# A change to a kernel

A Trainium2 kernel in raw Bass. Each change is traced through the code before it is run; then its result is given, and at the end why.

## The inputs

From the reference program:

~~~python
D_MODEL = 1024
BATCH = 1
SEQ = 256
DEPTH = 2
GRID_W = 64
CTX_LEN = 256
N_Q_HEADS = 8
N_KV_HEADS = 2
HEAD_DIM = 64
ATTN_WIDTH = N_Q_HEADS * HEAD_DIM
KV_WIDTH = N_KV_HEADS * HEAD_DIM
Q_BLOCK = 128
ROPE_THETA = 10000.0
POOL_WINDOWS = (2, 4, 8, 16)
N_POOL_GROUPS = 4
POOL_GROUP_DIM = 128
POOL_WIDTH = N_POOL_GROUPS * POOL_GROUP_DIM
MIX_IN_WIDTH = ATTN_WIDTH + 2 * KV_WIDTH + POOL_WIDTH
MIX_OUT_WIDTH = ATTN_WIDTH + POOL_WIDTH
CONV_WIDTH = D_MODEL
CONV_K = 3
N_EXPERTS = 16
EXPERT_FF = 1024
CAPACITY_FACTOR = 2
NORM_EPS = 1e-6
DEEPNORM_ALPHA = (2 * DEPTH) ** 0.25
DEEPNORM_BETA = (8 * DEPTH) ** -0.25
H_A = 8
NOPE = 64
ROPE_D = 32
V_A = 64
Q_LORA = 256
KV_LORA = 128
W_A = H_A * V_A
H_B = 8
HD_B = 64
W_B = H_B * HD_B
H_C = 8
HD_C = 64
W_C = H_C * HD_C
DECAY_LORA = 64
AAA_LORA = 64
MV_LORA = 32
SHIFT_COLS = 3 * W_C + DECAY_LORA + AAA_LORA
RWKV_DECAY_SCALE = 0.606531
GN_EPS = 64e-5
EPS = 1e-6
NEG_INF = -1e30
IN_COLS = sum(IN_SIZES)
def setup_inputs(seed=0):
    out = dict(first_inputs(seed))
    for name, value in second_inputs(seed + 1).items():
        if name != "x":
            out[name + "_2"] = value
    return out
def setup_inputs(seed=0):
    import zlib
    import numpy as np
    out = dict(_drawn_inputs(seed))
    spreads = {}
    factors = {'ctx': 8.0,
     'c_ctx': 3.175,
     'b_mod': 5.926,
     'q_norm_g': 8.0,
     'k_norm_g': 8.0,
     'pool_scale': 8.0,
     'mla_qa_g_2': 8.0,
     'mla_kva_g_2': 8.0,
     'mla_q_g_2': 8.0,
     'mla_knope_g_2': 8.0,
     'mla_krope_g_2': 8.0,
     'fox_q_g_2': 8.0,
     'fox_k_g_2': 8.0,
     'rwkv_k_k_2': 4.613,
     'rwkv_lnx_g_2': 6.202,
     'rwkv_lnx_b_2': 6.457}
    for name, (base, spread) in spreads.items():
        noise = np.random.default_rng([zlib.crc32(name.encode()), seed]).standard_normal(out[name].shape)
        drawn = base * np.exp(spread * noise) if base else spread * noise
        out[name] = __import__('jax').numpy.asarray(drawn.astype(out[name].dtype))
    for name, factor in factors.items():
        out[name] = (out[name] * factor).astype(out[name].dtype)
    return out
~~~

## The kernel

This version passes the check below. Parts that the changes do not touch are left out, as marked.

~~~python
from contextlib import ExitStack
import numpy as np
import concourse.bass as bass
from concourse import mybir
F32 = mybir.dt.float32
U32 = mybir.dt.uint32
ALU = mybir.AluOpType
ACT = mybir.ActivationFunctionType
AX_X = mybir.AxisListType.X
P = 128
T = 256
TT = T // P
D = 1024
KD = D // P
E = 16
CAP = 2 * T // E
EG = 4
NG = E // EG
HALF = 512
ALPHA = 4.0 ** 0.25
EPS = 1e-6
GN_EPS = 64e-5
RING = 4
WIDE = 8
# ... lines 25 to 30 stand in the diff
DECAY = 0.606531
NEG = -1e30
LEVELS = 6
H2 = 8
FILL_POINTS = ["open", "down", "lora", "kk_sum", "rk_sum", "tok"] + ["level"] * (LEVELS - 1) + [
    "w1", "gh", "y0", "move1", "move2", "read", "gn_mean", "gn_sum"]
FILL = dict(tok=6, level=3, w1=2, gh=2, y0=2, move1=1, move2=1, read=2, gn_mean=4)
FILLS = {(0, 0): dict(FILL, open=6, down=0, lora=5, kk_sum=15, rk_sum=8, gn_sum=27),
         (1, 0): dict(FILL, open=4, down=2, lora=11, kk_sum=14, rk_sum=8, gn_sum=22),
         (0, 1): dict(FILL, open=0, down=0, lora=6, kk_sum=15, rk_sum=8, gn_sum=32)}
FILLS[1, 1] = FILLS[0, 1]
BRANCHES = (2, 0, 1)
NORM_FILL = (0, 6, 6, 10, 4, 6, 8, 8, 16, 16, 16)
ATT_FILL = (6, 0) + (6, 5) * 6 + (6, 6) * 2
C_Q, C_KV, K_R, F_F, G_A, F_Q, F_K, F_V, G_B = 0, 256, 384, 416, 424, 936, 1448, 1960, 2472
SH, G_C, MG = 2984, 4648, 5160
def _put(parts, offsets, name, a):
    a = np.asarray(a, np.float32)
    a = a.reshape(a.shape[0], -1)
    full = np.zeros((P, a.shape[1]), np.float32)
    full[:a.shape[0]] = a
    offsets[name] = (sum(x.shape[1] for x in parts), a.shape[1])
    parts.append(full)
def common_tables():
    parts, at = [], {}
    _put(parts, at, "ident", np.eye(P))
# ... lines 57 to 65 left out
    parts, at = [], {}
# ... lines 67 to 88 left out
    parts, at = [], {}
# ... lines 90 to 108 left out
def second_rows(inp=None):
    parts, at = [], {}
    def row(name, a, n):
        a = np.zeros(n, np.float32) if a is None else np.asarray(a)
        _put(parts, at, name, np.repeat(a[None], P, 0))
    for layer in range(2):
        g = lambda n: None if inp is None else inp[n + "_2"][layer]
        turned = lambda x: None if x is None else np.concatenate([x[16:], x[:16]])
        q, k = g("mla_q_g"), g("mla_krope_g")
        q = None if q is None else q[64:]
# ... lines 119 to 123 left out
def param_columns(inp=None):
    f = (lambda n: inp[n]) if inp is not None else (lambda n: None)
    parts, at = [], {}
    def col(name, a, tiles, rows=P):
        a = np.zeros((tiles, rows), np.float32) if a is None else np.asarray(a).reshape(tiles, rows)
        _put(parts, at, name, a.T)
    def sub(a, *i):
        return None if a is None else np.asarray(a)[i]
    col("cond", None if inp is None else np.stack([f("c")[0], f("c_ctx")]), 2 * KD)
    for layer in range(2):
        b = sub(f("b_mod"), layer)
        for m in (0, 1, 3, 4):
            col(f"b_mod{layer}{m}", None if b is None else b[m * D:(m + 1) * D], KD)
        for n in ("ln_mix_g", "ln_mix_b"):
            col(f"{n}{layer}", sub(f(n), layer), KD)
    two = lambda a: None if a is None else np.tile(a, 2)
# ... lines 140 to 143 left out
    for layer in range(2):
# ... lines 145 to 148 left out
        gain = lambda x: None if x is None else np.concatenate([x[:64], np.ones(32, np.float32)])
# ... lines 150 to 158 left out
class Signal:
    def __init__(self, handle, marks):
        self.handle, self.marks, self.value, self.period = handle, marks, 0, 0
    def up(self, *key):
        self.value += 1
        self.marks[key] = self.value
        return self.handle, 1
    def again(self, *key):
        return self.handle, 1
    def at(self, *key):
        return self.handle, self.marks.get(key, 1)
    def turn(self, g, *key):
        return self.handle, g * self.marks.get("period", 1) + self.marks.get(key, 1)
# ... lines 172 to 178 left out
MOD_GROUPS = {"front": [(0, j) for j in range(4)],
# ... lines 180 to 192 left out
for _c in MOD_ORDER:
    _unit = next((q for q in MOD_QUADS if _c in q), [_c])
    if _unit not in MOD_UNITS:
        MOD_UNITS.append(_unit)
def weight_stream(w):
# ... lines 198 to 200 left out
    def add(key, src):
        order.append((key, src))
# ... lines 203 to 206 left out
    for layer in range(2):
# ... lines 208 to 223 left out
        for s in range(3 * KD * NG):
            add(("expert", layer, s), None)
    for layer in range(2):
# ... lines 227 to 233 left out
        def merge(b, j):
            a = MG + b * D + j * HALF
# ... lines 236 to 247 left out
        merge(1, 1)
        for b in BRANCHES:
            add(("proj", layer, b), rows(w[("w_pa_2", "w_pb_2", "w_pc_2")[b]][layer]))
        for j in range(2):
            add(("out", layer, j), rows(w["w_out_2"][layer][:, j * HALF:(j + 1) * HALF]))
    return order
def two_block_program(nc, w, out, cum_rows, marks, order):
    number = {key: n for n, (key, _) in enumerate(order)}
    widened = number[("mod", 1, 1)]
    narrowed = number[("in", 0, "rkv", 0)]
    place, arrived, occupant, latest = [], [], [], {}
    early, rounds = len(EARLY), 0
    wide = [s for s in range(WIDE) if s not in EARLY] + [EARLY[(widened + i) % early] for i in range(early)]
    for n, (key, _) in enumerate(order):
        if n < widened:
            place.append(EARLY[n % early])
        elif key[0] == "expert" and key[2] in (WIDE, WIDE + 1):
            place.append(key[2])
        elif key[0] == "expert" and key[2] == WIDE - 1:
            place.append(PIECED)
        elif n < narrowed:
            place.append(wide[rounds % WIDE])
            rounds += 1
        else:
            if n == narrowed:
                narrow = sorted(range(RING), key=lambda s: latest[s])
# ... lines 274 to 280 stand in the diff
        view[key] = shape
        starts.append(start)
        start += P * shape[0] * shape[1] if shape else 0
    tab_at, first_at, second_at, par_at = (f()[1] for f in (common_tables, first_tables, second_tables, param_columns))
    width = second_tables()[0].shape[1]
    second_at.update({k: (o + width, n) for k, (o, n) in second_rows()[1].items()})
    n_tab, n_first, n_second, n_par = (w[n].shape[1] for n in ("tables", "tables_first", "tables_second", "params"))
    with ExitStack() as ctx:
        def sb(name, cols, dt=F32):
            return ctx.enter_context(nc.sbuf_tensor(name, [P, cols], dt))
        ring = sb("ring", RING * SLOT)
        h_t = sb("h", TT * D)
        h = h_t[:, :].rearrange("p (a d) -> p a d", a=TT)
        ln_t = sb("ln", 2 * D)
        ln = ln_t[:, :].rearrange("p (a d) -> p a d", a=2)
        gate_t = sb("gate", 2 * D)
        gate = gate_t[:, :].rearrange("p (a d) -> p a d", a=2)
        tab = sb("tab", n_tab)
        tab2 = sb("tab2", max(n_first + 320, n_second + 1024))
        par = sb("par", n_par)
        small_t = sb("small", 1152)
        arena = sb("arena", ARENA)
        ps_t = ctx.enter_context(nc.psum_tensor("ps", [P, 8 * HALF], F32))
        def bank(b, n=HALF):
            return ps_t[:, b * HALF:b * HALF + n]
        def T1(name):
            o, n = tab_at[name]
            return tab[:, o:o + n]
        def T2(name, which=first_at):
# ... lines 310 to 329 left out
        def S(name):
            if name not in signals:
                handle = ctx.enter_context(nc.semaphore(name))
                signals[name] = Signal(handle, marks.setdefault(name, {}))
            return signals[name]
        landed = [ctx.enter_context(nc.semaphore(f"weights_landed{s}")) for s in range(WIDE + 3)]
        used = ctx.enter_context(nc.semaphore("weights_used"))
        EXTRA = 7840
        def room(n, cols):
            s = place[n]
            if s == WHOLE:
                return arena[:, 2048:2048 + cols]
            if s < RING:
                return ring[:, s * SLOT:s * SLOT + cols]
            return arena[:, EXTRA + (s - RING) * SLOT:EXTRA + (s - RING) * SLOT + cols]
        def halves_of(n):
            return (ln_t[:, 0:2 * D], tab2[:, 0:2 * D])
        def pieces_of(n):
            late = arena[:, 7168:7168 + HALF]
            return ((0, gate_t[:, 0:D]), (6 * HALF, arena[:, D:2 * D]), (2 * HALF, small_t[:, 0:HALF]), (4 * HALF, tab2[:, 2 * D:2 * D + HALF]),
# ... lines 350 to 353 left out
        def slot(key, *dims):
            k, n = view[key] or (EG, D)
            return room(number[key], k * n).rearrange("p (k n) -> p k n", k=k)
        def has_landed(key):
            n = number[key]
            return landed[place[n]], arrived[n]
        def consumed(key):
            return used, number[key] + 1
        loads = {}
        def loaded(name, n=1):
            if name not in loads:
                loads[name] = ctx.enter_context(nc.semaphore("loaded_" + name))
            return loads[name], 16 * n
# ... lines 367 to 380 left out
        ff = dict(xg=sc.take(1024, KD), hg=sc.take(1024), acc=sc.take(2048, TT), ht=sc.take(1024, KD), ye=sc.take(1024),
                  pick=sc.take(1024, TT), weighed=sc.take(256, TT), put_g=sc.take(256), vals=sc.take(32), ex=sc.take(32, TT),
                  st=sc.take(16))
        pn = dict(t=ff["acc"], st=sc.take(24, TT), mv=sc.take(4, TT), rs=sc.take(6, TT))
        assert sc.top <= EXTRA, sc.top
        ff.update(wk=Scratch().take(256), chosen=Scratch(256).take(256), rank=Scratch(512).take(256), ut=Scratch(4096).take(2048, KD))
# ... lines 387 to 418 left out
        s2 = dict(ht=sc.take(2048, KD), oc=sc.take(1024, 4))
# ... lines 420 to 425 left out
        xn_tok = arena[:, 4096:4096 + TT * D].rearrange("p (a d) -> p a d", a=TT)
# ... lines 427 to 438 left out
        rw.update(prod=sc.take(512, 2, 4), lev0=sc.take(512, 4, 2), wk=sc.take(1024, 4, 2), v_tok=sc.take(512, 4, 2),
# ... lines 440 to 450 left out
        at2 = dict(oa=oa, ob=gate_t[:, D:2 * D].rearrange("p (j t) -> p j t", j=4), cq=sc.take(512, 2), ckv=sc.take(256),
# ... lines 452 to 503 left out
        def filled_by(l, p, point):
            before = sum(FILLS[l, 0][x] for x in FILL_POINTS) if p else 0
            return (before + sum(FILLS[l, p][x] for x in FILL_POINTS[:point + 1])) // (2 * KD)
# ... lines 507 to 531 left out
        def _(sp):
            issue = list(range(len(order)))
            for layer in range(2):
                pieced = number[("expert", layer, WIDE - 1)]
                issue.remove(pieced + 3)
                issue.insert(issue.index(pieced), pieced + 3)
            for n in issue:
                key, shape = order[n]
                if occupant[n] is not None:
                    sp.wait_ge(used, occupant[n] + 1)
                elif n >= widened:
                    sp.wait_ge(*consumed(("mix_in", 2)))
                    sp.wait_ge(*S("norm_dve").at("out", ("first", 2)))
                if key[0] == "expert":
                    _, layer, s = key
                    src = w["experts"][layer][s // (3 * KD), s % (3 * KD)]
                    if place[n] == HALVED:
                        sp.wait_ge(*S("post_pool").at("h", layer, 1))
                        for i, part in enumerate(halves_of(n)):
                            sp.dma_start(part, src[:, i * 2 * D:(i + 1) * 2 * D]).then_inc(landed[HALVED], 16)
                    elif place[n] == PIECED:
                        sp.wait_ge(*consumed(("mix_out", layer, 1)))
                        sp.wait_ge(*S("post_dve").at("weighed", layer, 0, 1, 1))
                        for i, (first, part) in enumerate(pieces_of(n)):
                            if i == PIECES - 1 and layer == 0:
                                sp.wait_ge(*S("mod_pe").at("fold", *MOD_GROUPS["held"][0]))
                            sp.dma_start(part, src[:, first:first + part.shape[1]]).then_inc(landed[PIECED], 16)
# ... lines 559 to 565 stand in the diff
                    sp.dma_start(m0["ut"].rearrange("p k t -> p (k t)"), w["x_t"]).then_inc(loaded("x_t")[0], 16)
                c = shape[0] * shape[1]
                sp.dma_start(room(n, c), w["stream"][starts[n]:starts[n] + P * c].rearrange("(p c) -> p c", p=P)
                             ).then_inc(landed[place[n]], 16)
                if key == ("mix_in", 3):
                    sp.dma_start(m0["uc"].rearrange("p k t -> p (k t)"), w["ctx_t"]).then_inc(loaded("ctx_t")[0], 16)
                if key == ("mix_in", 1):
                    sp.dma_start(tab2[:, 0:n_first], w["tables_first"]).then_inc(loaded("tables_first")[0], 16)
            for a in range(TT):
                sp.wait_ge(*S("second_dve").at("residual", 1, a))
                sp.dma_start(out[0, a * P:(a + 1) * P], h[:, a]).then_inc(loaded("result")[0], 16)
            sp.wait_ge(*loaded("result", TT))
        @block.scalar
        def _(act):
            A = nc.scalar.activation
            act.dma_start(par[:, :], w["params"]).then_inc(loaded("params")[0], 16)
            def condition():
                act.wait_ge(*loaded("params"))
                o = par_at["cond"][0]
                A(md["sig"], par[:, o:o + 16], ACT.Sigmoid).then_inc(*S("mod_act").up("sigmoid"))
            def mod_part(l, j):
                if (l, j) != mod_unit((l, j))[-1]:
                    return
                act.wait_ge(*consumed(("mod", l, j)))
                if mod_before((l, j), 2):
                    act.wait_ge(*S("mod_pe").at("fold", *mod_before((l, j), 2)))
                A(parts[mod_half((l, j))], bank(mod_bank((l, j))), ACT.Copy).then_inc(*S("mod_act").up("part", l, j))
            def turned(name, dst, a, scale, bias):
                act.wait_ge(*S("turn_pe").at(name, a, 0))
                for k in range(4):
                    src = bank(4 + 2 * a)[:, k * P:(k + 1) * P]
                    if bias is None:
                        A(dst[:, k, a * P:(a + 1) * P], src, ACT.Copy, scale=scale(k)).then_inc(*S("turn_act").up(name, a, k))
                    else:
                        A(dst[:, k, a * P:(a + 1) * P], src, ACT.Identity, scale=scale(k), bias=bias(k)
# ... lines 601 to 663 left out
            def router_norm(l):
# ... lines 665 to 672 left out
                for a, half in ((0, 0), (0, 1), (1, 0)):
                    act.wait_ge(*Sp.at("turned", l, a, half))
                    A(ff["ut"][:, 4 * half:4 * half + 4, a * P:(a + 1) * P], bank(4 + 2 * a + half).rearrange("p (k n) -> p k n", k=4),
                      ACT.Copy).then_inc(*S("route_act").up("ut", l, a, half))
                deviation(1)
            def ffn(l):
                Sa, Sp, Sv = S("ffn_act"), S("ffn_pe"), S("ffn_dve")
                act.wait_ge(*Sv.at("neg_max", l))
                for a in range(TT):
                    A(ff["ex"][:, a], ff["ex"][:, a], ACT.Exp, bias=ff["st"][:, 2 + a:3 + a],
                      accum_out=ff["st"][:, 4 + a:5 + a]).then_inc(*Sa.up("ex", l, a))
# ... lines 684 to 686 left out
                Sx, Spx = S(f"expert{l}_act"), S(f"expert{l}_pe")
                base = number[("expert", l, 0)]
                Sx.open_loop()
                with act.Fori(0, NG) as g:
                    for k in range(1, KD, 2):
                        act.wait_ge(*Spx.turn(g, "gather", k))
                        A(ff["xg"][:, k], bank(6)[:, k // 2 * P:k // 2 * P + P], ACT.Identity, scale=modcol[:, l, 3, k, 0:1],
                          bias=modcol[:, l, 2, k, 0:1]).then_inc(*Sx.up("xg", k))
                    act.wait_ge(used, g * (3 * KD) + (base + KD))
                    A(ff["hg"], ps_t[:, 0:2 * HALF], ACT.Silu).then_inc(*Sx.up("silu"))
                    for b in range(2):
                        act.wait_ge(*Spx.turn(g, "turned", b))
                        A(ff["ht"][:, 4 * b:4 * b + 4], bank(6 + b).rearrange("p (k n) -> p k n", k=4), ACT.Copy
                          ).then_inc(*Sx.up("ht", b))
                Sx.close_loop(NG)
            def layer_norm(l, a):
# ... lines 703 to 708 left out
                A(st[:, 42 + a:43 + a], st[:, 40 + a:41 + a], ACT.Ln, scale=1.0 / D, bias=T1("eps")).then_inc(*Sa.up("log_ms", l, a))
                act.wait_ge(*Sa.at("log_ms", l, a))
                A(st[:, 44 + a:45 + a], st[:, 42 + a:43 + a], ACT.Exp, scale=-0.5).then_inc(*Sa.up("root", l, a))
            def layer_turn(l, a):
                turned(f"sec{l}", s2["ht"], a, lambda k: PC(f"norm_g{l}", k), None)
            def second(l):
# ... lines 715 to 721 left out
                for n in range(4):
# ... lines 723 to 726 left out
                    if n < 3:
                        src = ps_t[:, 2 * n * HALF:(2 * n + 2) * HALF].rearrange("p (j t) -> p j t", j=4)
                        A(s2["raw"][:, n % 2, :, 1:257], src, ACT.Copy).then_inc(*Sa.up("raw", l, n))
# ... lines 730 to 744 left out
            def fill_out(l, n):
                key, i, dst = fill_jobs(l)[n]
                act.wait_ge(*(consumed(key) if i else S("fill_pe").at(l, n)))
                src = bank(fill_bank(n)).rearrange("p (j t) -> p j t", j=2)
                if key[2] == "merge":
                    A(dst, src, ACT.Tanh, scale=0.5).then_inc(*S("fill_act").up(l, n))
                else:
                    A(dst, src, ACT.Silu).then_inc(*S("fill_act").up(l, n))
            def recurrence(l, p):
# ... lines 754 to 786 left out
                for i, (n, c) in enumerate((("v_tok", 0), ("bh_tok", 0), ("kh_tok", 0), ("wk", 64))):
# ... lines 788 to 798 left out
                A(rw["wk"][:, :, :, 0:64], bank(4).rearrange("p (r h n) -> p r h n", r=4, h=2), ACT.Copy).then_inc(*Sa.up("w1", *K))
# ... lines 800 to 821 left out
            def attention_parts(l):
# ... lines 823 to 834 left out
                def square(name, a):
                    u = (name, a)
                    act.wait_ge(*(Tp.at("made", l, *u) if name in "qk" else S("weave_act").at(l, 2 * (name == "fk") + a)))
                    before = {("q", 0): ("k", 1), ("q", 1): ("q", 0), ("fq", 0): ("q", 1), ("fk", 0): ("fq", 0), ("fk", 1): ("fq", 1)}.get(u)
                    if before:
                        act.wait_ge(*Tv.at("sum", l, *before))
                    if u == ("fq", 1):
                        act.wait_ge(*Tv.at("roped", l, 1))
                    src = made_in(name, a)
                    A(squares_of(name, a).rearrange("p (h n) -> p h n", h=H2), src, ACT.Square).then_inc(*Ta.up("square", l, *u))
# ... lines 845 to 941 left out
            act.dma_start(small_t[:, 0:512].rearrange("p (g d) -> p g d", g=4),
                          w["w_pool_grp"].rearrange("p (g d) -> p g d", g=4)).then_inc(loaded("small")[0], 16)
            act.wait_ge(*S("mod_dve").at("columns", 0, 1))
            for i, (n, x) in enumerate((("x_t", "ut"), ("ctx_t", "uc"))):
                act.wait_ge(*loaded(n))
# ... lines 947 to 949 left out
            act.dma_start(h_t[:, :], w["x"]).then_inc(loaded("x")[0], 16)
# ... lines 951 to 972 left out
        def _(pe):
            M = nc.tensor.matmul
            def mod_fold(l, j):
# ... lines 976 to 988 left out
                elif len(unit) == 4:
# ... lines 990 to 992 left out
                    if g == "front":
                        pe.wait_ge(*loaded("tables"))
# ... lines 995 to 1001 left out
                if summed and g != "held":
                    mm.then_inc(used, 1)
                else:
                    mm.then_inc(*S("mod_pe").up("fold", l, j))
            def mod_chunk(l, j, fold=True):
# ... lines 1007 to 1021 left out
                mm.then_inc(used, 1)
# ... lines 1023 to 1028 left out
            def turn(name, src, a, ready):
                pe.wait_ge(*ready(a))
                for k in range(KD):
                    mm = nc.tensor.transpose(bank(4 + 2 * a + k // 4)[:, k % 4 * P:k % 4 * P + P], src[:, a, k * P:(k + 1) * P],
# ... lines 1033 to 1053 left out
            def norm_swap(u, last, rows, n, swap, bufs):
                pe.wait_ge(*S("norm_dve").at("xn", u))
                if last is not None:
                    pe.wait_ge(*S("norm_dve").at("t2", last))
                M(bank(7)[0:rows, 0:n], swap, bufs["xn"][0:rows, 0:n], start=True, stop=True
                  ).then_inc(*S("norm_pe").up("swap", u))
            def mixer0():
# ... lines 1061 to 1064 left out
                for j in range(4):
# ... lines 1066 to 1070 left out
                    if j % 2:
                        mm.then_inc(used, 1)
# ... lines 1073 to 1075 left out
                pe.wait_ge(*loaded("tables_first"))
# ... lines 1077 to 1093 left out
                mm.then_inc(used, 1)
# ... lines 1095 to 1104 left out
                mm.then_inc(used, 1)
                mod_fold(*gate_chunks[0])
                mod_chunk(*gate_chunks[1], fold=False)
            def attention0():
# ... lines 1109 to 1129 left out
                for w_ in range(9):
# ... lines 1131 to 1145 left out
                    if w_ == 0:
                        pe.wait_ge(*loaded("small"))
# ... lines 1148 to 1183 left out
            def mix_out(l, mix):
                for a in range(TT):
                    for j in range(2):
# ... lines 1187 to 1196 left out
                        for i in range(KD):
# ... lines 1198 to 1203 left out
                            if l == 0 and i == 0 and a + j == 1:
                                mm.then_inc(used, 1)
                        if a:
                            mm.then_inc(used, 1)
# ... lines 1208 to 1212 left out
            def mixer1():
# ... lines 1214 to 1224 left out
                by_halves(0, slot(first), ut, 1).then_inc(used, 1)
                mod_fold(*early[0])
                for n, j in enumerate((2, 4, 3, 5, 0, 1)):
# ... lines 1228 to 1243 left out
                    mm.then_inc(used, 1)
# ... lines 1245 to 1249 left out
            def ffn(l):
# ... lines 1251 to 1253 left out
                for a in range(TT):
                    for half in range(2):
                        pe.wait_ge(*S("post_dve").at("sum", l, 0, a, half))
                        for k in range(4 * half, 4 * half + 4):
                            mm = nc.tensor.transpose(bank(4 + 2 * a + half)[:, k % 4 * P:k % 4 * P + P], t[:, a, k * P:(k + 1) * P],
                                                     T1("ident"))
                        mm.then_inc(*Sr.up("turned", l, a, half))
                for a in range(TT):
                    for half in range(2):
                        pe.wait_ge(*S("route_dve" if a and half else "route_act").at("ut", l, a, half))
                        for k in range(4 * half, 4 * half + 4):
                            mm = M(bank(a, E), ff["ut"][:, k, a * P:(a + 1) * P], rt["w"][:, k, 0:E], start=k == 0, stop=k == KD - 1)
                    mm.then_inc(*Sp.up("logits", l, a))
                if l == 0:
                    for c in MOD_GROUPS["held"]:
                        mod_fold(*c)
                pe.wait_ge(*Sv.at("share", l, 1))
                for a in range(TT):
                    mm = nc.tensor.transpose(bank(1)[0:E, a * P:(a + 1) * P], ff["ex"][:, a], T1("ident"))
                mm.then_inc(*Sp.up("shares", l))
                pe.wait_ge(*Sv.at("rank", l))
                for a in range(TT):
                    mm = nc.tensor.transpose(bank(3)[:, a * E:(a + 1) * E], ff["rank"][0:E, a * P:(a + 1) * P], T1("ident")[0:E, 0:E])
                mm.then_inc(*Sp.up("ranks", l))
                Sx, Sax, Svx = (S(f"expert{l}_{e}") for e in ("pe", "act", "dve"))
# ... lines 1279 to 1291 stand in the diff
                                   tile_position=(0, 32 * e))
                    return mm
                Sx.open_loop()
                for g in range(NG):
                    up = Sx.again if g else Sx.up
                    pe.wait_ge(*Sv.at("pick", l, min(g, 1)))
                    def gather(k):
                        for a in range(TT):
                            mm = M(bank(7 - k % 2)[:, k // 2 * P:k // 2 * P + P], h[:, a, k * P:(k + 1) * P], ff["pick"][:, a, g * P:(g + 1) * P],
                                   start=a == 0, stop=a == 1)
                        mm.then_inc(*up("gather", k))
                    if g == 0:
                        pe.wait_ge(*S("post_dve").at("h", l, 0, 0))
                        pe.wait_ge(*S("post_pool").at("h", l, 1))
                    gather(0)
                    gather(1)
                    for k in range(KD):
                        pe.wait_ge(*(Sax if k % 2 else Svx).turn(g, "xg", k))
                        products(0, ff["xg"], k, streamed(g, 0, k)).then_inc(used, 1)
                        if k + 2 < KD:
                            gather(k + 2)
                    pe.wait_ge(*Svx.turn(g, "weighed"))
                    for a in range(TT):
                        mm = nc.tensor.transpose(bank(4)[:, a * P:(a + 1) * P], ff["weighed"][:, a], T1("ident"))
                    mm.then_inc(*up("put"))
                    for k in range(KD):
                        products(2, ff["xg"], k, streamed(g, 1, k)).then_inc(used, 1)
                    for b in range(2):
                        pe.wait_ge(*Svx.turn(g, "hidden", b))
                        for i in range(4):
                            k = 4 * b + i
                            mm = nc.tensor.transpose(bank(6 + b)[:, i * P:(i + 1) * P], ff["hg"][:, k * P:(k + 1) * P],
                                                     T1("ident"))
                        mm.then_inc(*up("turned", b))
# ... lines 1326 to 1332 stand in the diff
                            if a == 0:
                                pe.wait_ge(*Svx.turn(g, "ye", half))
                            M(bank(2 * a + half), ff["put_g"][:, a * P:(a + 1) * P], ff["ye"][:, half * HALF:(half + 1) * HALF],
                              start=True, stop=True).then_inc(*up("y", a, half))
                Sx.close_loop(NG)
            def second(l):
                Sa, Sp, Sv = S("second_act"), S("second_pe"), S("second_dve")
                ht = s2["ht"]
                first = ("in", l, "rkv", 0)
                normed = lambda a: Sv.at("normed", l, a)
                turn(f"sec{l}", xn_tok, 0, normed)
                turned(f"sec{l}", 0)
                pe.wait_ge(*has_landed(first))
                by_halves(0, slot(first), ht, 0, range(3))
                turn(f"sec{l}", xn_tok, 1, normed)
                by_halves(0, slot(first), ht, 0, (3,))
                turned(f"sec{l}", 1)
                by_halves(0, slot(first), ht, 1).then_inc(used, 1)
                def tiles(key, banks, lhs0=0, n=4):
                    for i in range(n):
                        mm = project(bank(banks[i // 2])[:, i % 2 * T:i % 2 * T + T],
                                     lambda k: slot(key)[:, k, lhs0 + i * P:lhs0 + (i + 1) * P], lambda k: ht[:, k])
                    return mm
                for n in range(1, 3):
                    key = ("in", l, "rkv", n)
                    pe.wait_ge(*has_landed(key))
                    tiles(key, (2 * n, 2 * n + 1)).then_inc(used, 1)
                key = ("in", l, "lora")
                pe.wait_ge(*has_landed(key))
                tiles(key, (6,), n=1).then_inc(used, 1)
                pe.wait_ge(*loaded("small2", 3 * l + 3))
# ... lines 1364 to 1379 left out
                for p in range(2):
                    recurrence(l, p, lora, ht, filler)
                attention_parts(l)
            def fill_tiles(l):
                for n, (key, i, _) in enumerate(fill_jobs(l)):
# ... lines 1385 to 1388 left out
                    for x in range(2):
                        for k in range(KD):
                            c = (2 * i + x) * P
                            mm = M(bank(fill_bank(n))[:, x * T:x * T + T], slot(key)[:, k, c:c + P], s2["ht"][:, k],
                                   start=k == 0, stop=k == KD - 1)
                            if x and k == KD - 1:
                                if i:
                                    mm.then_inc(used, 1)
# ... lines 1397 to 1399 left out
            def weave_tiles(l):
                for n, (key, i, _) in enumerate(weave_jobs(l)):
# ... lines 1402 to 1404 left out
                    for x in range(2):
                        for k in range(KD):
                            if key[2] == "merge":
                                c = (2 * i + x) * P
                                mm = M(bank(fill_bank(n))[:, x * T:x * T + T], slot(key)[:, k, c:c + P], s2["ht"][:, k],
                                       start=k == 0, stop=k == KD - 1)
                            elif (x * KD + k) % 2 == 0:
                                kk = (x * KD + k) // 2
                                mm = M(bank(fill_bank(n)), s2["ht"][:, kk, i * P:(i + 1) * P], slot(key)[:, kk],
                                       start=kk == 0, stop=kk == KD - 1)
                            if (x, k) == ((1, KD - 1) if key[2] == "merge" else (1, KD - 2)):
                                if i:
                                    mm.then_inc(used, 1)
# ... lines 1418 to 1420 left out
            def recurrence(l, p, lora, ht, filler):
# ... lines 1422 to 1465 left out
                src = (lambda tt, jj: s2["rkv"][:, 2, 2 * p + jj, tt * P:(tt + 1) * P],
# ... lines 1467 to 1469 left out
                for i in range(4):
# ... lines 1471 to 1474 left out
                    for r, (jj, tt) in enumerate(pairs):
                        mm = nc.tensor.transpose(bank(4 + i % 2)[:, r * P:(r + 1) * P], src[i](tt, jj), T1("ident"))
# ... lines 1477 to 1481 left out
                inv, prod, wk, gh = rw["inv"], rw["prod"], rw["wk"], rw["gh"]
# ... lines 1483 to 1542 left out
                for hh in range(2):
                    pe.wait_ge(*Sv.at("inv", *K, LEVELS - 1, hh))
                    for r, rows in blocks(hh):
                        mm = M(bank(2 + hh)[rows, r * P:(r + 1) * P], inv[rows, hh, 1 - hh, r], wk[rows, r, hh], start=True, stop=True)
# ... lines 1547 to 1581 left out
                def latent(a):
# ... lines 1583 to 1587 left out
                    mm = project(bank(a)[:, 0:G_A], lambda k: ht[:, k, a * P:(a + 1) * P], lambda k: slot(key)[:, k])
                    if a:
                        mm.then_inc(used, 1)
# ... lines 1591 to 1625 left out
            def attention_parts(l):
# ... lines 1627 to 1679 left out
                M(sums[:, 8:16], T2("until", second_at), tk["gate"][:, 2, 8:16], start=False, stop=True).then_inc(used, 1)
# ... lines 1681 to 1689 left out
                for a in range(TT):
                    mm = M(bank(2 + a), at2["ckv"][:, a * P:(a + 1) * P], wkv[:, :, 64:P], start=True, stop=True)
                    mm.then_inc(*((used, 1) if a else Sp.up("values", l)))
# ... lines 1693 to 1710 left out
                for x, b in enumerate(BRANCHES):
# ... lines 1712 to 1721 left out
                    mm.then_inc(used, 1)
                for j in range(2):
                    pe.wait_ge(*has_landed(("out", l, j)))
                last = BRANCHES[2]
                for a in range(TT):
                    for j in range(2):
                        key = ("out", l, j)
                        for k in range(KD):
                            if a == 0 and j == 0 and k % 2 == 0:
                                pe.wait_ge(*Sv.at("merged", l, last, k // 2))
                            if a == 0 and k == 0:
                                pe.wait_ge(*Sv.at("merged", l, last, j))
                            mm = M(bank(2 * a + j), merged[:, k, a * P:(a + 1) * P], slot(key)[:, k], start=k == 0, stop=k == KD - 1)
                        if a:
                            mm.then_inc(used, 1)
# ... lines 1737 to 1799 left out
        def _(ve):
# ... lines 1801 to 1809 left out
            def mod_gate(l, j):
                if j % 6 == 4:
                    ve.wait_ge(*loaded(f"gate_bias{j // 6}", l + 1))
# ... lines 1813 to 1815 left out
            def mod_sum(l, j):
# ... lines 1817 to 1819 left out
                before = mod_before((l, j), 2)
                ve.wait_ge(*(consumed(("mod",) + before) if mod_place(before)[0] in MOD_KEPT else S("mod_pe").at("fold", *before)))
# ... lines 1822 to 1829 left out
            def mod_columns(l, group, *which):
                Sv = S("mod_dve")
                last = MOD_GROUPS[group][-1]
                ve.wait_ge(*(consumed(("mod",) + last) if group == "late" else S("mod_pe").at("fold", *last)))
# ... lines 1834 to 1839 left out
            def turned(name, dst, a, scale, bias):
                ve.wait_ge(*S("turn_pe").at(name, a, 1))
                for k in range(4, KD):
                    src = bank(5 + 2 * a)[:, k % 4 * P:k % 4 * P + P]
                    if bias is None:
                        V.tensor_scalar(dst[:, k, a * P:(a + 1) * P], src, scale(k), None, ALU.mult).then_inc(*S("turn_dve").up(name, a, k))
                    else:
                        V.tensor_scalar(dst[:, k, a * P:(a + 1) * P], src, scale(k), bias(k), ALU.mult, ALU.add
# ... lines 1848 to 1850 left out
            def norm(u, x, rows, n, gain, dst, bufs, rope=None, last_swap=None):
# ... lines 1852 to 1862 left out
                if last_swap is not None:
# ... lines 1864 to 1879 left out
            def mixer0():
                Sv = S("turn_dve")
                q2 = m0["q"].rearrange("p (u j) t -> p u (j t)", u=2)
                ve.wait_ge(*loaded("tables_first"))
# ... lines 1884 to 1937 left out
            def router_weights(l):
# ... lines 1939 to 1942 left out
                ve.wait_ge(*loaded("router", l + 1))
# ... lines 1944 to 1954 left out
            def router_norm(l, ready):
                Sv, Sr, Sa = S("post_dve"), S("route_dve"), S("post_act")
                ve.wait_ge(*S("route_pe").at("sum", l))
                V.scalar_tensor_tensor(out=rt["w"][:, :, 0:E], in0=bank(4, E).unsqueeze(1).to_broadcast([P, KD, E]), scalar=-1.0 / D,
                                       in1=rt["w"][:, :, 0:E], op0=ALU.mult, op1=ALU.add).then_inc(*Sr.up("centered", l))
                V.tensor_copy(rt["row"], bank(4, 2 * E)[:, E:2 * E]).then_inc(*Sr.up("row", l))
                ve.wait_ge(*loaded("ln", 4 * l + 2))
                if l == 0:
                    ve.wait_ge(*loaded("x"))
# ... lines 1964 to 1987 left out
                V.tensor_copy(ff["ut"][:, 4:KD, P:T], bank(7).rearrange("p (k n) -> p k n", k=4)).then_inc(*Sr.up("ut", l, 1, 1))
# ... lines 1989 to 1991 left out
                for a in range(TT):
                    ve.wait_ge(*S("ffn_pe").at("logits", l, a))
                    V.scalar_tensor_tensor(out=ff["ex"][:, a], in0=bank(a, E), scalar=pn["rs"][:, a, 1:2], in1=rt["row"],
                                           op0=ALU.mult, op1=ALU.add).then_inc(*S("ffn_dve").up("logits", l, a))
            def post_norm(l, part, ready, between):
                Sv = S("post_dve")
                ve.wait_ge(*loaded("ln", 2 * (2 * l + part) + 2))
# ... lines 1999 to 2060 left out
            def ffn(l):
                Sa, Sp, Sv = S("ffn_act"), S("ffn_pe"), S("ffn_dve")
                wk, vals, st = ff["wk"][0:E], ff["vals"][0:E], ff["st"]
                ve.wait_ge(*Sv.at("logits", l, 1))
                V.tensor_reduce(st[:, 0:2], ff["ex"], AX_X, ALU.max
# ... lines 2066 to 2073 left out
                for a in range(TT):
                    V.tensor_scalar(ff["ex"][:, a], ff["ex"][:, a], st[:, 6 + a:7 + a], None, ALU.mult
# ... lines 2076 to 2079 left out
                for r in range(4):
                    if r:
                        ve.wait_ge(*Sv.at("wk", l, r - 1))
                    m8, left = vals[:, 8 * r:8 * r + 8], wk if r else bank(1, T)[0:E]
                    V.max(m8, left).then_inc(*Sv.up("max8", l, r))
                    ve.wait_ge(*Sv.at("max8", l, r))
                    V.match_replace(wk, m8, left, -1.0).then_inc(*Sv.up("wk", l, r))
                ve.wait_ge(*Sv.at("wk", l, 3))
                chosen, rank = ff["chosen"][0:E], ff["rank"][0:E]
                V.tensor_scalar(chosen, wk, 0.0, None, ALU.is_lt).then_inc(*Sv.up("chosen", l))
# ... lines 2090 to 2095 left out
                def of_groups(ap, first, end):
                    return ap[:, :, first * EG:end * EG].unsqueeze(3).to_broadcast([P, TT, (end - first) * EG, CAP])
                def pick(first, end):
                    n = (end - first) * EG
                    V.tensor_tensor(ff["pick"][:, :, first * P:end * P].rearrange("p a (e s) -> p a e s", e=n),
                                    T2("slots").unsqueeze(1).unsqueeze(1).to_broadcast([P, TT, n, CAP]),
                                    of_groups(ranks, first, end), ALU.is_equal).then_inc(*Sv.up("pick", l, min(first, 1)))
                ve.wait_ge(*Sp.at("ranks", l))
                pick(0, 1)
                Sx, Sax, Spx = (S(f"expert{l}_{e}") for e in ("dve", "act", "pe"))
                base = number[("expert", l, 0)]
                Sx.open_loop()
                for g in range(NG):
                    up = Sx.again if g else Sx.up
                    for k in range(0, KD, 2):
                        if g == 0 and k == 4:
                            pick(1, NG)
                        ve.wait_ge(*Spx.turn(g, "gather", k))
                        V.tensor_scalar(ff["xg"][:, k], bank(7)[:, k // 2 * P:k // 2 * P + P], modcol[:, l, 3, k, 0:1],
                                        modcol[:, l, 2, k, 0:1], ALU.mult, ALU.add).then_inc(*up("xg", k))
                    if g == 0:
                        ve.wait_ge(used, base + KD)
                    if g == 1:
                        ve.wait_ge(*Sv.at("pick", l, 1))
                    V.tensor_tensor(ff["weighed"].rearrange("p a (e s) -> p a e s", e=EG),
                                    ff["pick"][:, :, g * P:(g + 1) * P].rearrange("p a (e s) -> p a e s", e=EG),
                                    of_groups(ff["ex"], g, g + 1), ALU.mult).then_inc(*up("weighed"))
                    ve.wait_ge(*Spx.turn(g, "put"))
                    V.tensor_copy(ff["put_g"], bank(4, T)).then_inc(*up("put"))
                    ve.wait_ge(used, g * (3 * KD) + (base + 2 * KD))
                    ve.wait_ge(*Sax.turn(g, "silu"))
# ... lines 2127 to 2134 stand in the diff
                        continue
                    for a in range(TT):
                        ve.wait_ge(*Spx.turn(g, "y", a, 1))
                        y = ps_t[:, 2 * a * HALF:(2 * a + 2) * HALF]
                        if g:
                            V.tensor_tensor(ff["acc"][:, a], y, ff["acc"][:, a], ALU.add).then_inc(*up("acc", a))
                        else:
                            V.scalar_tensor_tensor(out=ff["acc"][:, a], in0=h[:, a], scalar=ALPHA, in1=y, op0=ALU.mult, op1=ALU.add
                                                   ).then_inc(*up("acc", a))
                Sx.close_loop(NG)
            def layer_scale(l, a):
                ve.wait_ge(*S("second_act").at("root", l, a))
                V.tensor_scalar(xn_tok[:, a], h[:, a], at2["stat"][:, 44 + a:45 + a], None, ALU.mult
                                ).then_inc(*S("second_dve").up("normed", l, a))
            def layer_turn(l, a):
                turned(f"sec{l}", s2["ht"], a, lambda k: PC(f"norm_g{l}", k), None)
            def second(l):
                Sa, Sp, Sv = S("second_act"), S("second_pe"), S("second_dve")
                if l == 0:
                    layer_scale(l, 1)
                for i in range(2):
                    V.memset(s2["raw"][:, i, :, 0:1], 0.0).then_inc(*Sv.up("edge", l, i))
                layer_turn(l, 1)
                ve.wait_ge(*Sv.at("edge", l, 1))
                for n in range(4):
# ... lines 2160 to 2186 left out
            def recurrence(l, p):
# ... lines 2188 to 2212 left out
                V.tensor_tensor(rw["eLm"], rw["L"], rw["lw"], ALU.subtract).then_inc(*Sv.up("before", *K))
# ... lines 2214 to 2471 left out
            for i, (n, x) in enumerate((("x_t", "ut"), ("ctx_t", "uc"))):
                ve.wait_ge(*loaded(n))
# ... lines 2474 to 2480 left out
            summed = lambda l: lambda a, half: S(f"expert{l}_pe").turn(NG - 1, "y", a, half)
# ... lines 2482 to 2500 left out
        def _(po):
            G = nc.gpsimd
            def gate_bias(l, i):
# ... lines 2504 to 2506 left out
                po.dma_start(gate[:, i], w["b_mod"][l:l + 1, m * D:(m + 1) * D].to_broadcast([P, D])
                             ).then_inc(loaded(f"gate_bias{i}")[0], 16)
            def ln_params(l, part, last):
                if last is not None:
                    po.wait_ge(*last)
                for i, n in enumerate(("ln_mix_g", "ln_mix_b") if part == 0 else ("ln_ffn_g", "ln_ffn_b")):
                    po.dma_start(ln[:, i], w[n][l:l + 1, :].to_broadcast([P, D])).then_inc(loaded("ln")[0], 16)
            def router_norm(l):
                So = S("post_pool")
                po.wait_ge(*loaded("ln", 4 * l + 2))
# ... lines 2517 to 2520 left out
            def router(l):
                if l:
                    po.wait_ge(*S("route_dve").at("w", 0, 1))
                po.dma_start(small_t[:, 512:640], w["w_router"][l]).then_inc(loaded("router")[0], 16)
            def lora_weights(l):
                for dst, src in ((small_t[:, 0:512], w["rwkv_lora"][l]),
                                 (small_t[:, 512:640], w["rwkv_v_down_2"]),
                                 (small_t[0:32, 640:1152], w["rwkv_v_up_2"][0])):
                    po.dma_start(dst, src).then_inc(loaded("small2")[0], 16)
            def decays(l):
                Sv, Sd = S("att_dve"), S("decay_pool")
                po.wait_ge(*S("tok_dve").at("rows", l))
                po.dma_start(cum_rows[l], tk["rows"]).then_inc(loaded("cum_rows")[0], 16)
                if l == 0:
                    lora_weights(1)
                po.wait_ge(*loaded("cum_rows", l + 1))
                po.wait_ge(*S("tok_dve").at("sum", l, "fk", 1))
                po.wait_ge(*S("tok_pe").at("turned", l, "fk", 1))
                po.dma_start(at2["cum"], cum_rows[l:l + 1].to_broadcast([P, TT * H2, P])).then_inc(loaded("cum")[0], 16)
                po.wait_ge(*loaded("cum", l + 1))
# ... lines 2541 to 2553 left out
            def second(l):
                Sv, So = S("second_dve"), S("second_pool")
                if l == 0:
                    po.wait_ge(*consumed(("expert", 1, HALVED)))
                    po.dma_start(tab2[:, 0:n_second], w["tables_second"]).then_inc(loaded("tables_second")[0], 16)
# ... lines 2559 to 2594 left out
            po.wait_ge(*consumed(("expert", 0, WIDE - 1)))
            gate_bias(1, 0)
            ln_params(0, 1, consumed(("expert", 0, HALVED)))
# ... lines 2598 to 2601 left out
            ln_params(1, 1, consumed(("expert", 1, HALVED)))
            second(0)
            second(1)
def host_arrays(inp):
# ... lines 2606 to 2622 left out
    a["stream"] = np.concatenate([x.ravel() for _, x in order if x is not None])
    a["experts"] = np.empty((2, NG, 3, KD, P, EG, D), np.float32)
    for m, name in enumerate(("w_exp_gate", "w_exp_up", "w_exp_down")):
        a["experts"][:, :, m] = inp[name].reshape(2, NG, EG, KD, P, D).transpose(0, 1, 3, 4, 2, 5)
    a["experts"] = a["experts"].reshape(2, NG, 3 * KD, P, EG * D)
    return a, [(key, None if x is None else x.shape[1:]) for key, x in order]
def declare(nc, arrays):
    w = {n: nc.dram_tensor("in_" + n, arrays[n].shape, F32, kind="ExternalInput").ap() for n in INPUTS}
    cum_rows = nc.dram_tensor("cum_rows", (2, TT * H2, P), F32, kind="Internal").ap()
    return w, nc.dram_tensor("out_0", (1, T, D), F32, kind="ExternalOutput").ap(), cum_rows
# ... lines 2633 to 2643 left out
~~~

## The check

Each version is built for the chip and then run in the instruction-level simulator with its race detector on. The run must end, and the outputs must be finite and agree with the reference within bounds. A version can fail by a data race, a semaphore race, a deadlock, NaN or inf, wrong values, a read of memory that it has not written, or a refusal by the build. The simulator fills memory that was never written with NaN and refuses most reads of bytes that still belong to an earlier tile.

## Change 1, to the kernel above

~~~diff
--- before.py
+++ after.py
@@ -25,6 +25,7 @@
 EARLY = (0, 1, 2, 3, 6, 7)
 WHOLE, HALVED, PIECED = WIDE, WIDE + 1, WIDE + 2
 PIECES = 6
+LAST = 3 * KD * NG - 1
 ARENA = 24832
 SLOT = 8 * HALF
 CH = 64
@@ -274,7 +275,8 @@
             place.append(narrow[(n - narrowed) % RING])
         before = latest.get(place[n])
         occupant.append(before)
-        arrived.append((arrived[before] if before is not None else 0) + {HALVED: 32, PIECED: 16 * PIECES}.get(place[n], 16))
+        split = key[0] == "expert" and key[2] == LAST
+        arrived.append((arrived[before] if before is not None else 0) + (32 if split else {HALVED: 32, PIECED: 16 * PIECES}.get(place[n], 16)))
         latest[place[n]] = n
     view, starts, start = {}, [], 0
     for key, shape in order:
@@ -559,7 +561,12 @@
                     else:
                         if place[n] == WHOLE:
                             sp.wait_ge(*S("post_act").at("centered", layer))
-                        sp.dma_start(room(n, EG * D), src).then_inc(landed[place[n]], 16)
+                        if s == LAST:
+                            for f in range(2):
+                                cut = lambda x: x.rearrange("p (e f n) -> p e f n", e=EG, f=2)[:, :, f]
+                                sp.dma_start(cut(room(n, EG * D)), cut(src)).then_inc(landed[place[n]], 16)
+                        else:
+                            sp.dma_start(room(n, EG * D), src).then_inc(landed[place[n]], 16)
                     continue
                 if key == ("mix_in", 0):
                     sp.dma_start(tab[:, :], w["tables"]).then_inc(loaded("tables")[0], 16)
@@ -1279,13 +1286,16 @@
                 base = number[("expert", l, 0)]
                 def streamed(g, m, k):
                     i = base + (3 * g + m) * KD + k
-                    pe.wait_ge(landed[place[i]], arrived[i])
+                    pe.wait_ge(landed[place[i]], arrived[i] - (16 if i - base == LAST else 0))
                     if place[i] == PIECED:
                         return lambda e, f: piece_of(i, e * D + f * HALF)
                     parts_of = halves_of(i) if place[i] == HALVED else (room(i, EG * D)[:, 0:2 * D], room(i, EG * D)[:, 2 * D:])
                     return lambda e, f: parts_of[e // 2][:, e % 2 * D + f * HALF:e % 2 * D + (f + 1) * HALF]
-                def products(b, x, k, wk):
+                def products(b, x, k, wk, last=None):
                     for half in range(2):
+                        if last is not None and half:
+                            mm.then_inc(*S(f"tail{l}_pe").up("half"))
+                            pe.wait_ge(landed[place[last]], arrived[last])
                         for e in range(EG):
                             mm = M(bank(b + half)[32 * e:32 * e + 32], x[:, k, 32 * e:32 * e + 32],
                                    wk(e, half), start=k == 0, stop=k == KD - 1,
@@ -1326,7 +1336,7 @@
                     for k in range(KD):
                         if k % 4 == 0:
                             pe.wait_ge(*Sax.turn(g, "ht", k // 4))
-                        mm = products(4, ff["ht"], k, streamed(g, 2, k))
+                        mm = products(4, ff["ht"], k, streamed(g, 2, k), base + LAST if g == NG - 1 and k == KD - 1 else None)
                         mm.then_inc(used, 1)
                     for a in range(TT):
                         for half in range(2):
@@ -2127,8 +2137,11 @@
                     for b in range(2):
                         V.tensor_tensor(ff["hg"][:, b * HALF:(b + 1) * HALF], bank(2 + b), ff["hg"][:, b * HALF:(b + 1) * HALF],
                                         ALU.mult).then_inc(*up("hidden", b))
-                    ve.wait_ge(used, g * (3 * KD) + (base + 3 * KD))
                     for b in range(2):
+                        if g == NG - 1 and b == 0:
+                            ve.wait_ge(*S(f"tail{l}_pe").at("half"))
+                        else:
+                            ve.wait_ge(used, g * (3 * KD) + (base + 3 * KD))
                         V.tensor_tensor(ff["ye"][:, b * HALF:(b + 1) * HALF], bank(4 + b), gate[:, 1, b * HALF:(b + 1) * HALF], ALU.mult
                                         ).then_inc(*up("ye", b))
                     if g == NG - 1:
~~~

### Trace

1. The hunks in order.
   - Hunk 1 adds `LAST = 3 * KD * NG - 1`, which is 3·8·4−1 = 95.
   - Hunk 2 makes `arrived` grow by 32 for an expert entry with index 95.
   - Hunk 3 has SP load that entry with two DMAs. Each takes one `f` half of every expert row, and both increment `landed[place[n]]` by 16.
   - Hunk 4 has `streamed` wait for `arrived[i] - 16` on entry 95. It also gives `products` a `last` argument, which puts an increment of `tail{l}_pe` and a second wait on `landed` between the halves.
   - Hunk 5 passes `base + LAST` at g = 3, k = 7.
   - Hunk 6 has VectorE wait on `tail{l}_pe` for the first `ye` half at g = 3 (bank 4), and on `used` otherwise.

2. Placement of entry 95. `key[2]` is 95, so it is none of 7, 8 and 9. Expert entries lie between `widened` and `narrowed`, so the place comes from `wide[rounds % WIDE]`, one of slots 0 to 7. The split branch in SP is in the final `else`, which is reached because the place is neither HALVED nor PIECED. `place[n] == WHOLE` is false. The producer and the `arrived` table agree: two increments of 16, table growth 32. The next occupant of the slot adds its 16 to the new total, so later full waits remain consistent.

3. Shapes of the two DMAs. `room(n, EG * D)` is [128, 4096]. The rearrangement with e=4, f=2 leaves n = 512, and `[:, :, f]` gives [128, 4, 512] with an expert step of 1024 columns. `src` is [128, 4096] by `a["experts"].reshape(2, NG, 3 * KD, P, EG * D)` and is cut alike. Dim 0 steps partitions, the last dim is contiguous with 2 KiB runs, and the rest stay inside the row. For f=0 the columns are e·1024 to e·1024+511. The product lambda for half 0 reads `parts_of[e // 2][:, e % 2 * D + f * HALF: ...]`, the same columns. `cut` is used at once in the loop, so there is no late-binding fault. Bounds and coverage close.

4. Slot reuse. SP executes `sp.wait_ge(used, occupant[n] + 1)` before either DMA, so both writes follow the old occupant's matmuls. The next occupant waits for the `used` increment of entry 95. That increment comes from `mm.then_inc(used, 1)` on the last matmul of half 1, which follows both halves. Write-after-read is covered.

5. PE at g = 3, k = 7. `streamed(3, 2, 7)` has i = base + (9+2)·8 + 7 = base + 95, so the subtraction applies exactly there. Let V be the slot's semaphore value when the previous occupant had landed. Then `arrived[i]` is V+32, and the first wait is for V+16. Four matmuls for half 0 follow, reading the f=0 columns. The last carries `tail{l}_pe`, then PE waits for V+32, and four matmuls for half 1 follow. The full wait covers the second half.

6. Does V+16 prove that the f=0 DMA landed? SP issues both DMAs back to back:
   `for f in range(2): ... sp.dma_start(...).then_inc(landed[place[n]], 16)`
   There is no wait between them. Both can therefore be in flight on one semaphore. The Trainium skill's DMA page says that each participating SDMA engine contributes its own increment, that engines finish independently, and that completion is not FIFO per issuing engine. With 128 partitions k is 16, so each DMA posts sixteen +1 writes. Suppose eleven engines have finished both DMAs and five have finished neither. The count is V+22, and `wait_ge(V+16)` passes while forty partitions of the f=0 half are still stale. The same page warns of exactly this sharing and asks for one semaphore per in-flight slot. The suspicion stands: V+16 can be met by increments of the f=1 DMA.

7. Could another line restore the order? The SP queue order does not, since issue order is not completion order by that page. The wait for `arrived[last]` comes only after the half-0 matmuls, so it cannot protect them. The `Sax` wait for `ht` concerns ScalarE output only. No printed line between the two issues and the half-0 reads closes it.

8. Is this pattern the same as the older multi-DMA slots? HALVED posts two DMAs and grows `arrived` by 32, and PIECED posts six and grows it by 96. Their reads go through `pe.wait_ge(landed[place[i]], arrived[i])`, the full sum in each case. `loaded("result", TT)` also waits for the full 32, and for `lora_weights` the reader waits for 3·l+3 transfers, with the next three issued from `decays` after waits on later work. Those waits need every increment issued so far, so the order of completion is immaterial. The new wait is of a different kind, a threshold in the middle of two outstanding DMAs.

9. The tail semaphore. `S("tail0_pe").up("half")` runs once for l = 0 and the l = 1 version has its own name, so each reaches 1 and `.at("half")` is 1. The increment is attached to an actual matmul (`mm` of half 0, e = 3), and matmuls complete in program order, so it signals that bank 4 is whole after k = 7. VectorE waits for it outside any reset. PE needs no VectorE result between the halves, so there is no cycle.

10. VectorE and PSUM. At g = 3, `ye` half 0 reads bank 4 while PE writes bank 5 for half 1. The banks differ, so no collision. The write to `ff["ye"]` half 0 must follow the g = 2 `y` matmuls that read it. Those precede the `tail` matmul in PE order, which closes it. Half 1 takes the `else` branch and waits for `used` at 3·24 + base + 24 = base + 96, the increment of entry 95. For g below 3 both halves wait for that same style of count, merely twice. PE later waits for `ye` per half before each `y` matmul, as before.

11. Ranking. The only fault found is the V+16 wait of steps 5 and 6. Its immediate nature is a semaphore threshold that increments of either DMA can satisfy, which a race detector meets at the wait. The resulting read of unlanded columns is a secondary data race, and wrong values would need an unlucky timing. The forecast is a semaphore race on `landed[place[base + LAST]]`. The remaining uncertainty is whether the simulator treats two DMAs on the SP queue as completing in order.

Verdict before the run: it fails with a semaphore race (chance of passing: 14 in 100).

### Result

The version failed with a semaphore race.

~~~text
SemaphoreRace: PE (I-3412) waits for semaphore $106 weights_landed6 >= 240, which can be met by SP (I-301) (incremented it to 240) and also by SP (I-302) (incremented it to 256): on hardware the wait may pass after either.
~~~

## Trying a fix

Step 6 found it. On `weights_landed6`, V is 224: the PE wait I-3412 for 240 is `arrived[i] - 16`, and SP's I-301 and I-302, the split DMAs of hunk 3, may either supply it. The second half needs a semaphore of its own, with a full-count wait.

~~~diff
--- before.py
+++ after.py
@@ -276,6 +276,5 @@
         before = latest.get(place[n])
         occupant.append(before)
-        split = key[0] == "expert" and key[2] == LAST
-        arrived.append((arrived[before] if before is not None else 0) + (32 if split else {HALVED: 32, PIECED: 16 * PIECES}.get(place[n], 16)))
+        arrived.append((arrived[before] if before is not None else 0) + {HALVED: 32, PIECED: 16 * PIECES}.get(place[n], 16))
         latest[place[n]] = n
     view, starts, start = {}, [], 0
@@ -565,5 +564,5 @@
                             for f in range(2):
                                 cut = lambda x: x.rearrange("p (e f n) -> p e f n", e=EG, f=2)[:, :, f]
-                                sp.dma_start(cut(room(n, EG * D)), cut(src)).then_inc(landed[place[n]], 16)
+                                sp.dma_start(cut(room(n, EG * D)), cut(src)).then_inc(loaded("tail")[0] if f else landed[place[n]], 16)
                         else:
                             sp.dma_start(room(n, EG * D), src).then_inc(landed[place[n]], 16)
@@ -1287,5 +1286,5 @@
                 def streamed(g, m, k):
                     i = base + (3 * g + m) * KD + k
-                    pe.wait_ge(landed[place[i]], arrived[i] - (16 if i - base == LAST else 0))
+                    pe.wait_ge(landed[place[i]], arrived[i])
                     if place[i] == PIECED:
                         return lambda e, f: piece_of(i, e * D + f * HALF)
@@ -1296,5 +1295,5 @@
                         if last is not None and half:
                             mm.then_inc(*S(f"tail{l}_pe").up("half"))
-                            pe.wait_ge(landed[place[last]], arrived[last])
+                            pe.wait_ge(*loaded("tail", l + 1))
                         for e in range(EG):
                             mm = M(bank(b + half)[32 * e:32 * e + 32], x[:, k, 32 * e:32 * e + 32],
~~~

Each half now has one DMA on its semaphore, so both PE waits name their own data. The slot's table again grows by 16. Layer 1's `tail` increment follows a `used` count that PE reaches after layer 0's `tail` wait, so the shared name is safe. Reuse of the slot still waits for `used` after both halves. The risks are one more semaphore and a second fault that the first hid, perhaps around `tail{l}_pe`; both look small. Chance of passing: 88 in 100.

The patched version passed the check.

The pass confirms that the split load, the early half-0 matmuls and the tail signal run free of the race, and that no second fault that the check finds was hidden; the patched version was not run on a chip. The patch cures the fault: the two halves are on different semaphores, each with a full-count wait. It keeps the early start of half 0 and costs one more semaphore.

## Why change 1 failed

The rule comes from the message and from the Trainium skill's DMA page: engines post their increments independently, so a total between those of two DMAs in flight on one semaphore proves neither of them. Before the change entry 95 was a single DMA, and PE waited for its full count with `pe.wait_ge(landed[place[i]], arrived[i])`. A chip could be harmed: half-0 matmuls could read columns that have not landed (not run).

The trace in hindsight. The forecast was right. Step 6 decided it, and its count holds: eleven engines done with both DMAs give V+22, and five undone engines leave 5·8 = 40 partitions stale. Step 8's contrast also holds: the HALVED and PIECED waits ask for the full 32 and 96. One side remark is false: step 10 says that PE waits for `ye` before each `y` matmul, but the wait stands under `if a == 0`, so it comes before two of the four. PE's program order covers the other two, and the forecast does not rest on it. Step 2's slot range rested partly on left-out lines of the stream order; the semaphore named in the message, `weights_landed6`, confirms slot 6 for the load that it reports. The doubt at the end of step 11, whether two DMAs on the SP queue count as ordered, is settled in the simulator for the increments of these two DMAs on one semaphore: they do not. The patched version passed with the signals of steps 9 and 10 unchanged, in line with what those steps say of the tail semaphore and of banks 4 and 5.

To carry over. When one load is split into several DMAs so that a reader can start early, check that no wait asks for a total between their increments on a shared semaphore, unless the increment that it does not count is ordered after the wait or after the increments that it counts. Give the part awaited early its own semaphore, or give one to the rest, and check that its next use follows the earlier wait or the increments which that wait counts.
